# A change to a kernel

A Trainium2 kernel in Tile. Each change is traced through the code before it is run; then its result is given, and at the end why.

## The inputs

From the reference program:

~~~python
D_MODEL = 1024
BATCH = 1
SEQ = 512
DEPTH = 1
N_MEM = 256
Q_BLOCK = 128
RMS_EPS = 1e-6
NEG_INF = -1e30
ROPE_THETA = 10000.0
POS_OFFSET_MAX = 1024
DIFF_HEADS = 8
DIFF_HALF_DIM = 32
DIFF_V_DIM = 2 * DIFF_HALF_DIM
DIFF_QK_WIDTH = DIFF_HEADS * 2 * DIFF_HALF_DIM
DIFF_WIDTH = DIFF_HEADS * DIFF_V_DIM
MLA_HEADS = 8
MLA_Q_RANK = 256
MLA_KV_RANK = 128
MLA_NOPE_DIM = 64
MLA_ROPE_DIM = 32
MLA_QK_DIM = MLA_NOPE_DIM + MLA_ROPE_DIM
MLA_V_DIM = 64
MLA_WIDTH = MLA_HEADS * MLA_V_DIM
MIX_WIDTH = DIFF_WIDTH + MLA_WIDTH
IN_SPLITS = (DIFF_QK_WIDTH,
             2 * DIFF_QK_WIDTH,
             2 * DIFF_QK_WIDTH + DIFF_WIDTH,
             2 * DIFF_QK_WIDTH + DIFF_WIDTH + MLA_Q_RANK,
             2 * DIFF_QK_WIDTH + DIFF_WIDTH + MLA_Q_RANK + MLA_KV_RANK)
IN_PROJ_WIDTH = IN_SPLITS[-1] + MLA_ROPE_DIM
MEM_HEADS = 4
MEM_HEAD_DIM = 128
MEM_WIDTH = MEM_HEADS * MEM_HEAD_DIM
N_GROUPS = 4
EXPERTS_PER_GROUP = 8
N_EXPERTS = N_GROUPS * EXPERTS_PER_GROUP
def setup_inputs(seed=0):
    out = dict(first_inputs(seed))
    for name, value in second_inputs(seed + 1).items():
        if name != "x":
            out[name + "_2"] = value
    return out
def setup_inputs(seed=0):
    import zlib
    import numpy as np
    out = dict(_drawn_inputs(seed))
    spreads = {}
    factors = {'diff_lambda_q2': 3.245,
     'diff_lambda_k2': 7.009,
     'norm_cross_g': 8.0,
     'norm_mem_g': 5.101,
     'b_group_router': 5.846,
     'b_expert_router': 3.158,
     'ln_mix_2': 3.029,
     'ln_ffn_2': 2.937,
     'ln_mem_2': 8.0,
     'gdn_norm_2': 5.245,
     'swa_sinks_2': 35.524,
     'ln_kv_2': 8.0}
    for name, (base, spread) in spreads.items():
        noise = np.random.default_rng([zlib.crc32(name.encode()), seed]).standard_normal(out[name].shape)
        drawn = base * np.exp(spread * noise) if base else spread * noise
        out[name] = jnp.asarray(drawn.astype(out[name].dtype))
    for name, factor in factors.items():
        out[name] = (out[name] * factor).astype(out[name].dtype)
    return out
~~~

## The kernel

This version passes the check below. Parts that the changes do not touch are left out, as marked.

~~~python
from contextlib import ExitStack
import numpy as np
import concourse.bass as bass
import concourse.tile as tile
# ... lines 5 to 10 stand in the diff
AX = mybir.AxisListType.X
PSUM = bass.MemoryType.PSUM
P = 128
# ... lines 14 to 19 stand in the diff
HI=0
HS=0
GPOS=2
GG="z0:g2:4"
NB1=0
XE="-"
MSEQ="v0 p1 h0 r0 v1 h1 p2 h2 c0 h3 c1 p3 h4 h5 k1 k0 n0 m0 h6 m1 h7 m2"
PQ=(0,4)
NB0=3
QP=6
BKBG=3
BKG=3
BA=2
BBT=3
BQGT=3
BVB=2
BSZ=2
BPAD=3
GL=5
XTRA=0
RB=8
EB=4
FB=4
SB3=7
PB=3
GSEQ="a0 z0 i0 v0 a1 s0 a2 i1 i2 v1 z1 s1 a3 v2 z2 s2 i3 a4 v3 z3 s3 i4 v4 a5 z4 s4 v5 i5 z5 m0 m1 s5 t0"
SB=2
LAG=2
QB=3
SEQ="m0 m1 q0 k t0 t1 a0 q1 t2 a1 q2 a2 q3 t3 a3 q4 a4 q5 a5"
NW=3
NH=3
MH=2
EPS = 1e-6
def _kc(w):
    k, n = w.shape
    return w.reshape(k // P, P, n).transpose(1, 0, 2)
def _units(w, ncol):
    a = _kc(w)
    n = w.shape[1] // ncol
# ... lines 60 to 65 left out
class Cols:
    def __init__(self):
        self.parts, self.off, self.n = [], {}, 0
    def add(self, name, a):
        a = np.asarray(a)
        if a.ndim == 1:
            a = a[:, None]
        assert a.shape[0] == P, (name, a.shape)
        self.off[name] = (self.n, a.shape[1])
        self.parts.append(a.astype(np.float32, copy=False))
        self.n += a.shape[1]
    def get(self):
        return np.ascontiguousarray(np.concatenate(self.parts, 1))
def _inv_freq(theta, dim):
    e = -np.arange(0, dim, 2, dtype=np.float32) / np.float32(dim)
# ... lines 81 to 85 left out
def constants():
# ... lines 87 to 89 left out
    c.add("ident", np.eye(P))
# ... lines 91 to 114 left out
    c.add("half", np.stack([r < 64, r >= 64], 1))
# ... lines 116 to 119 left out
    c.add("last", np.broadcast_to((r == P - 1)[:, None], (P, P)))
# ... lines 121 to 128 left out
        same = (r[:, None] // (2 * s)) == (r[None, :] // (2 * s))
# ... lines 130 to 143 left out
def pack(inp):
# ... lines 145 to 154 left out
    sm = smalls(g)
# ... lines 156 to 178 left out
    gu = np.concatenate([wg, wu], 2).reshape(16, 2, 4, 2, P, 512).transpose(0, 2, 4, 1, 3, 5)
# ... lines 180 to 191 left out
    for l in range(2):
# ... lines 193 to 199 left out
        gu = g["w_gate_up_2"][l]
        o[f"w_gu{l}"] = _units(np.concatenate(
            [gu.reshape(D, 2, 22, P).transpose(0, 2, 1, 3).reshape(D, 5632)], 1), P)
        dn = g["w_down_2"][l].reshape(2, 11, P, 8, P).transpose(0, 3, 2, 1, 4)
        o[f"w_dn{l}"] = np.ascontiguousarray(dn.reshape(16, P, 11 * P))
    w = g["swa_w_q_2"][0]
    qs = w[:, :768].reshape(D, 12, 64)
    o["w_swa"] = _units(np.concatenate([qs[:, order].reshape(D, 768), w[:, 768:]], 1), P)
# ... lines 208 to 212 left out
def smalls(g):
# ... lines 214 to 222 left out
    for l in range(2):
        s.add(f"ln_mix_2{l}", _fm(g["ln_mix_2"][l]))
        s.add(f"ln_ffn_2{l}", _fm(g["ln_ffn_2"][l]))
# ... lines 226 to 231 left out
class K:
    def __init__(self, tc, d, sm_off, phases=None, dbg=None):
        self.tc, self.nc, self.d = tc, tc.nc, d
        self.sm_off = sm_off
# ... lines 236 to 242 left out
    def on(self, ph):
        return self.phases is None or ph in self.phases
# ... lines 245 to 247 left out
    def cst(self, name, lo=0, hi=None):
        ph, o, n = self.cst_off[name]
        hi = n if hi is None else hi
        return self.cst_t[ph][:, o + lo:o + hi]
    def cst_load(self, pool, ph):
        src = self.d["cst_" + ph]
        self.cst_t[ph] = pool.tile([P, src.shape[1]], F32, name="cst_" + ph)
        self.nc.sync.dma_start(self.cst_t[ph], src)
    def sm(self, name, lo=0, hi=None):
        o, n = self.sm_off[name]
        hi = n if hi is None else hi
        return self.sm_t[:, o + lo:o + hi]
    def room(self, st, *, raw, parts):
        old = getattr(self, "rings", {k: [] for k in ("raw", "hi", "lo")})
        new = {}
        for k in old:
            n = raw if k == "raw" else parts
            p = [st.enter_context(self.tc.tile_pool(name=f"w{k}{len(old[k])}", bufs=n))] if n else []
            new[k] = old[k] + p * n
        self.rings, self.turn = new, {k: 0 for k in new}
        def back():
            self.rings, self.turn = old, {k: 0 for k in old}
        st.callback(back)
    def all_raw(self, st):
        old = self.rings
        r = [old[k] for k in ("raw", "hi", "lo")]
        self.rings = {"raw": sum(r, [])}
        self.turn = {"raw": 0}
        def back():
            self.rings, self.turn = old, {k: 0 for k in old}
        st.callback(back)
# ... lines 279 to 286 left out
    def ahead(self):
        if self.pre and len(self.pend) < NPRE // 2:
            old = self.rings, self.turn
            self.rings, self.turn = {"raw": [self.pre] * NPRE}, {"raw": 0}
            with self.tc.issue_after(self.last_load):
                self.pend.append(self.fetch(self.order.pop(0), 2)[0])
            self.rings, self.turn = old
    def piece(self, kind, dt):
        r = self.rings[kind]
        self.turn[kind] += 1
        return r[(self.turn[kind] - 1) % len(r)].tile([P, 1024], dt, name=kind, tag="w")
    def fetch(self, ap, kper):
        n = ap.shape[-1] // kper
        per = min(kper, 1024 // n)
        if kper % per and kper // per == 1:
            per = -(-kper // 2)
        tiles = []
        for c in range(0, kper, per):
            f = (min(c + per, kper) - c) * n
            t = self.piece("raw", F32)[:, :f]
            self.last_load = self.nc.sync.dma_start(t, ap[:, c * n:c * n + f]).ins
            tiles.append(t)
        return tiles, n, per
    def parts(self, raw):
        tiles, n, per = raw
        out = []
        for t in tiles:
            f = t.shape[1]
            hi, lo = (self.piece(k, F32R)[:, :f] for k in ("hi", "lo"))
            self.split(hi, lo, t, eng=self.lo_eng)
            out.append((hi, lo))
        def at(c, a, b):
            o = (c % per) * n
            return [t[:, o + a:o + b] for t in out[c // per]]
        return at
    def load(self, src, i, kper):
        return self.parts(self.early.pop(0) if self.early else self.fetch(src[i], kper))
    def mm3(self, ps, a, b, first, last):
        mm = self.nc.tensor.matmul
        mm(ps, a[0], b[0], start=first, stop=False)
        mm(ps, a[0], b[1], start=False, stop=False)
        mm(ps, a[1], b[0], start=False, stop=last)
    def split(self, hi, lo, src, scale=None, eng=None):
        nc = self.nc
        if scale is None:
            nc.scalar.activation(hi, src, AF.Copy)
            (eng or nc.vector).tensor_tensor(lo, src, hi.bitcast(F32), OP.subtract)
# ... lines 334 to 339 stand in the diff
        t = self.tiny.tile([P, 32], F32, name="rp", tag=tag)
        nc.vector.tensor_scalar(t[:, :n], sums, scale, EPS, op0=OP.mult, op1=OP.add)
        nc.gpsimd.tensor_tensor(out, t[:, :n], self.mhalf[:, :n], OP.pow)
    def stats(self, chunks, dim, tmp, ntok=T, bank=None, both=False):
        nc = self.nc
        acc = None
        for i, c in enumerate(chunks):
            s = tmp("sqt")[:, :ntok]
            if both and i % 2:
                nc.vector.tensor_tensor(s, c, c, OP.mult)
            else:
                nc.scalar.activation(s, c, AF.Square)
            if acc is None:
# ... lines 353 to 358 stand in the diff
            m = nc.tensor.matmul(ps[:, t:t + 1], acc[:, t * P:(t + 1) * P], self.ones[:, 0:1], start=True, stop=True)
        self.gates = [m.ins]
        rt = self.stat.tile([P, 4], F32, name="rt", tag="rt")[:, :nt]
        self.rpow(rt, ps[:, :nt], 1.0 / dim)
        pb = ps if bank else self.pmm.tile([P, T], F32, name="stb", tag="mm")
        bc = self.stat.tile([P, T], F32, name="rbc", tag="rbc")[:, :ntok]
        self.rows_of(bc, rt, pb)
        return rt, bc
    def rows_of(self, bc, rt, ps):
        nt = rt.shape[1]
        for t in range(nt):
            m = self.nc.tensor.matmul(ps[:, t * P:(t + 1) * P], rt[:, t:t + 1].to_broadcast([P, P]), self.cst("ident"),
                                      start=True, stop=True)
        self.gates.append(m.ins)
        self.rows_done = self.nc.vector.tensor_copy(bc, ps[:, :nt * P]).ins
    def two_norms(self, g1, g2, bank, pool):
        nc = self.nc
        V = nc.vector
        gg = pool.tile([P, 8, 3], F32, name="gg")
        V.tensor_tensor(gg[:, :, 0], self.sm(g1), self.sm(g2), OP.mult)
        V.tensor_tensor(gg[:, :, 1], self.sm(g1), self.sm(g1), OP.mult)
        V.memset(gg[:, :, 2], 1.0)
        hs = self.norm_split(lambda c: gg[:, c, 0:1], [int(k) for k in XE if k != "-"])
        sums = [bank.tile([P, T], F32, name=f"sum{t}", tag=f"sum{t}") for t in range(4)]
        for c in range(8):
            s = self.sq.tile([P, T], F32, name="sqt", tag="sq")
            nc.scalar.activation(s, self.x[c], AF.Square)
            for t in range(4):
                m = nc.tensor.matmul(sums[t][:, 0:2], s[:, t * P:(t + 1) * P], gg[:, c, 1:3], start=c == 0, stop=c == 7)
        r1, rt = pool.tile([P, 4], F32, name="r1"), self.stat.tile([P, 4], F32, name="rt", tag="rt")
        u = self.tiny.tile([P, 32], F32, name="rp", tag="rp")
        for t in range(4):
            V.tensor_scalar(u[:, t:t + 1], sums[t][:, 1:2], 1.0 / D, EPS, op0=OP.mult, op1=OP.add)
        nc.gpsimd.tensor_tensor(r1, u[:, 0:4], self.mhalf[:, 0:4], OP.pow)
        for t in range(4):
            V.scalar_tensor_tensor(u[:, 4 + t:5 + t], sums[t][:, 0:1], 1.0, r1[:, t:t + 1], op0=OP.mult, op1=OP.mult)
        V.tensor_tensor(u[:, 4:8], u[:, 4:8], r1, OP.mult)
        self.rpow(rt, u[:, 4:8], 1.0 / D)
        V.tensor_tensor(rt, rt, r1, OP.mult)
        rbc = self.stat.tile([P, T], F32, name="rbc", tag="rbc")
        rows = lambda: bank.tile([P, T], F32, name="stp", tag="mm")
        self.gates, self.nblk = [m.ins], NB1
        self.rows_of(rbc, rt, rows())
        r1bc = pool.tile([P, T], F32, name="r1bc")
        self.rows_of(r1bc, r1, rows())
        return hs, rt, rbc, r1bc
    def norm_split(self, gname, pool=()):
        gain = gname if callable(gname) else lambda c: self.sm(gname, c, c + 1)
        hs = []
        for c in range(8):
            if c % 4 == 0:
                hi, lo = self.half()
            self.split(hi[:, c % 4], lo[:, c % 4], self.x[c], gain(c), self.nc.gpsimd if c in pool else None)
            hs.append((hi[:, c % 4], lo[:, c % 4]))
        return hs
    def start(self, gname, both=False):
        hs = self.norm_split(gname)
        with self.tc.tile_pool(name="pst", bufs=1, space=PSUM) as q:
            r = (hs,) + self.xstats(q, both)
        self.nblk = 0
        return r
    def xstats(self, bank=None, both=False):
        return self.stats(self.x, D, lambda n: self.sq.tile([P, T], F32, name=n, tag="sq"), bank=bank, both=both)
    def half(self):
        return (self.xs.tile([P, 4, T], F32R, name="xh", tag="xh"), self.xs.tile([P, 4, T], F32R, name="xl", tag="xl"))
    def blk(self, w, j, hs, n=T, gate=None, late=0, bank=None):
        ps = bank or self.pmm.tile([P, T], F32, name="mmp", tag="mm")
        kc = len(hs)
        self.nblk += 1
        for c in range(kc):
            with ExitStack() as st:
                if gate and c >= late:
                    st.enter_context(self.tc.issue_after(gate))
                if self.nblk == 2:
                    st.enter_context(self.tc.issue_after(self.gates[c * 2 // kc]))
                self.mm3(ps[:, :n], w(c, j * P, (j + 1) * P), hs[c], c == 0, c == kc - 1)
        return ps[:, :n]
    def proj(self, src, j, hs, n=T, bank=None, gate=None, late=0):
        return self.blk(self.load(src, j, len(hs)), 0, hs, n, bank=bank, gate=gate, late=late)
    def few(self, w, hs, pool):
        nc = self.nc
        raw = self.fetch(w[0], 8)[0][0].rearrange("p (k n) -> p k n", k=8)
        st = self.piece("hi", F32R).rearrange("p (k n) -> p k n", k=8)
        self.split(st[:, :, 0:64], st[:, :, 64:128], raw)
        ps = self.pmm.tile([P, T], F32, name="mmp", tag="mm")
        for c in range(8):
            for k in range(2):
                nc.tensor.matmul(ps, st[:, c], hs[c][k], start=c + k == 0, stop=c == 7 and k == 1)
        o = pool.tile([P, T], F32, name="fewo", tag="fewo")
        nc.scalar.activation(o, ps, AF.Copy)
        pt = self.pmm.tile([P, T], F32, name="mmp", tag="mm")
        for t in range(4):
            nc.tensor.matmul(pt[:, t * 64:(t + 1) * 64], o[:, t * P:(t + 1) * P], self.cst("i2"), start=True, stop=True)
        return pt[:, 0:256].rearrange("p (a b) -> p a b", a=4)
    def out_proj(self, src, hs):
        for c in range(8):
            ps = self.proj(src, c, hs)
            self.nc.vector.tensor_tensor(self.x[c], ps, self.x[c], OP.add)
    def build(self):
        tc, nc, d = self.tc, self.nc, self.d
        with ExitStack() as st:
            e = lambda **k: st.enter_context(tc.tile_pool(**k))
            self.cp = e(name="const", bufs=1)
            self.stat = e(name="stat", bufs=2)
            self.tiny = e(name="tiny", bufs=3)
            self.xp = e(name="xp", bufs=8)
            self.xs = e(name="xs", bufs=3)
            self.room(st, raw=NW, parts=NH)
            self.sq = e(name="sq", bufs=3)
            self.pmm = e(name="pmm", bufs=2, space=PSUM)
# ... lines 469 to 476 left out
            nc.scalar.activation(cp.tile([P, 32], F32, name="warm"), self.mhalf, AF.Square)
            self.sm_t = cp.tile([P, d["sm"].shape[1]], F32, name="smt")
            nc.sync.dma_start(self.sm_t, d["sm"])
            for c in range(8):
                t = self.xp.tile([P, T], F32, name="x", tag="x")
                nc.sync.dma_start(t, d["xT"][:, c])
                self.x.append(t)
                if self.on("mix") and c in (0, 3):
                    self.early.append(self.fetch(d["w_qk"][0 if c == 0 else 4], 8))
            self.cst_load(cp, "all")
            dp = e(name="kvd", bufs=1, space=bass.MemoryType.DRAM)
# ... lines 488 to 519 left out
    def last_norm(self, gname):
        nc = self.nc
        tmp = lambda n: self.sq.tile([P, T], F32, name=n, tag="sq")
        gain = lambda c: self.sm(gname, c, c + 1)
        out = [t.rearrange("p a (b t) -> p (a b) t", b=2).bitcast(F32) for t in self.half()]
        acc = tmp("acc")
# ... lines 526 to 532 left out
        def write(half, bc):
            o, ts = out[half], slice(half * 256, half * 256 + 256)
            for c in range(8):
                if c in (1, 3):
                    nc.gpsimd.tensor_tensor(o[:, c], self.x[c][:, ts], bc, OP.mult)
                else:
                    nc.vector.scalar_tensor_tensor(o[:, c], self.x[c][:, ts], gain(c), bc, op0=OP.mult, op1=OP.mult)
                if c % 2:
                    (nc.sync if c % 4 > 1 else nc.scalar).dma_start(self.d["out"][:, c - 1:c + 1, ts], o[:, c - 1:c + 1])
        with self.tc.tile_pool(name="pst", bufs=2, space=PSUM) as q:
            for t0 in (0, 256):
                ts = slice(t0, t0 + 256)
                a = acc[:, ts]
                for c in (6, 7):
                    s = tmp("sqt")[:, ts]
                    nc.vector.tensor_tensor(s, self.x[c][:, ts], self.x[c][:, ts], OP.mult)
                    nc.vector.tensor_tensor(a, a, s, OP.add)
                ps = q.tile([P, T], F32, name="stp", tag="mm")
                for t in range(2):
                    m = nc.tensor.matmul(ps[:, t:t + 1], a[:, t * P:(t + 1) * P], self.ones[:, 0:1], start=True, stop=True)
                rt = self.stat.tile([P, 4], F32, name="rt", tag="rt")[:, 0:2]
                self.rpow(rt, ps[:, 0:2], 1.0 / D)
                bc = self.stat.tile([P, T], F32, name="rbc", tag="rbc")[:, 0:256]
                self.rows_of(bc, rt, ps[:, 256:512])
                if t0 == 0:
                    write(0, bc)
                    yield m.ins
                else:
                    write(1, bc)
    def mem_load(self, src, gname):
        nc = self.nc
        raw = [t[:, i * 256:i * 256 + 256] for t in self.fetch(src.rearrange("p a b -> p (a b)"), 8)[0] for i in range(4)]
        hi, lo = self.half()
        hi = hi.rearrange("p a (b t) -> p (a b) t", b=2)
        lo = lo.rearrange("p a (b t) -> p (a b) t", b=2)
        hs = []
        for c in range(8):
            self.split(hi[:, c], lo[:, c], raw[c], self.sm(gname, c, c + 1))
            hs.append((hi[:, c], lo[:, c]))
        rt, bc = self.stats(raw, D,
                            lambda n: self.sq.tile([P, T], F32, name=n, tag="sq"), ntok=256)
        return hs, rt, bc
    def mem_keys(self, m, wk, n, dst):
        nc = self.nc
        hs, rt, bc = m
        for j in range(0, n // P, 2):
            t = self.sq.tile([P, T], F32, name="mk", tag="sq")
            for i in range(2):
                ps = self.proj(wk, j + i, hs, 256)
                nc.vector.tensor_tensor(t[:, i * 256:i * 256 + 256], ps, bc, OP.mult)
            nc.sync.dma_start(dst[0][:, j * 256:j * 256 + 512], t)
    def mem_values(self, m, wv, n, dst):
        hs, rt, bc = m
        out = [self.sq.tile([P, T], F32, name="mv", tag="sq")[:, :n] for t in range(2)]
        for u in range(n // 256):
            self.tok_proj(out, wv, hs, rt, u)
        for t in range(2):
            self.nc.sync.dma_start(dst[1][:, t * n:t * n + n], out[t])
    def mem_kv(self, src, pool, n):
        t = pool.tile([P, 2, 2 * n], F32, name="memkv")
        for k in range(2):
            self.nc.sync.dma_start(t[:, k], src[k])
        return t[:, 0].rearrange("p (a b) -> p a b", b=256), t[:, 1].rearrange("p (a b) -> p a b", b=n)
    def mem_attn(self, q, kv, dh, mh, ml, wk, ps_s, ps_t, ps_o, part=range(4)):
# ... lines 597 to 599 left out
        for t in part:
            ts = slice(t * P, (t + 1) * P)
            po = ps_o.tile([P, 512], F32, name="po", tag="po")
            for pr in range(2):
                hh = (2 * pr, 2 * pr + 1) if dh == P else (pr, pr + 2)
                ps = ps_s.tile([P, 512], F32, name="sc", tag="sc").rearrange("p (a b) -> p a b", a=2)
                mn = self.tiny.tile([P, 4], F32, name="mn", tag="mn")
                sm = self.tiny.tile([P, 4], F32, name="sm", tag="sm")
                ex = wk.tile([P, 2, 256], F32, name="mex", tag="mex")
# ... lines 609 to 611 left out
                nc.vector.tensor_reduce(mn[:, 0:2], ps, AX, OP.min)
                for a in range(2):
                    nc.scalar.activation(ex[:, a], ps[:, a], AF.Exp, bias=mn[:, a:a + 1], scale=-1.0,
                                         accum_out=sm[:, a:a + 1])
                nc.vector.reciprocal(sm[:, 2:4], sm[:, 0:2])
                for a in range(2):
                    nc.vector.tensor_scalar(ex[:, a], ex[:, a], sm[:, 2 + a:3 + a], None, op0=OP.mult)
                pt = ps_t.tile([P, 512], F32, name="pt", tag="pt")
                for a in range(2):
                    for k in range(2):
                        i = 2 * a + k
                        nc.tensor.transpose(pt[:, i * P:(i + 1) * P], ex[:, a, k * P:(k + 1) * P], self.cst("ident"))
                pT = wk.tile([P, 512], F32, name="pT", tag="pT")
                nc.scalar.activation(pT, pt, AF.Copy)
# ... lines 626 to 629 left out
                        i = 2 * a + k
                        nc.tensor.matmul(po[r0:r0 + dh, c * P:(c + 1) * P], vt[:, k, h * dh:(h + 1) * dh],
                                         pT[:, i * P:(i + 1) * P], start=k == 0, stop=k == 1)
            self.split(mh[:, :, ts], ml[:, :, ts], po[:, :nch * P].rearrange("p (c t) -> p c t", c=nch))
    def cross(self):
        tc, nc, d = self.tc, self.nc, self.d
        with ExitStack() as st:
            e = lambda **k: st.enter_context(tc.tile_pool(**k))
            self.room(st, raw=1, parts=1)
            mp = e(name="crp", bufs=1)
            wk = e(name="crw", bufs=2)
            ps_s = e(name="ps_s", bufs=2, space=PSUM)
            ps_t = e(name="ps_t", bufs=2, space=PSUM)
            ps_o = e(name="ps_o", bufs=1, space=PSUM)
            if self.phases and not self.on("mix"):
                m = self.mem_load(d["memT"], "norm_mem_g")
                self.mem_keys(m, d["w_mem_k"], 512, self.kv1d)
                self.mem_values(m, d["w_mem_v"], 512, self.kv1d)
            kv = self.mem_kv(self.kv1d, mp, 512)
            hs, rt, bc = self.start("norm_cross_g")
            q = []
            for j in range(4):
                ps = self.proj(d["w_mem_q"], j, hs)
                self.ahead()
                t = mp.tile([P, T], F32, name=f"mq{j}")
                nc.vector.scalar_tensor_tensor(t, ps, -(128.0 ** -0.5), bc, op0=OP.mult, op1=OP.mult)
                q.append(t)
            mh, ml = self.half()
            self.mem_attn(q, kv, 128, mh, ml, wk, ps_s, ps_t, ps_o)
            hs = [(mh[:, c], ml[:, c]) for c in range(4)]
            for u in range(4):
                w = self.load(d["w_mem_o"], u, 4)
                self.ahead()
                for j in range(2):
                    ps = self.blk(w, j, hs)
                    c = 2 * u + j
# ... lines 666 to 704 stand in the diff
                        for k in range(2):
                            add(w[k], last[k], t, 256, gate, 0 if k else GL)
                        gate = next(end, None)
    def mem_kv2(self):
        d = self.d
        m = self.mem_load(d["mem2T"], "ln_mem_2")
        for l in range(2):
            self.mem_keys(m, d[f"w_mem_k2{l}"], 256, self.kv2d[l])
            self.mem_values(m, d[f"w_mem_v2{l}"], 256, self.kv2d[l])
    def gdn(self):
        tc, nc, d = self.tc, self.nc, self.d
        with ExitStack() as st:
            e = lambda **k: st.enter_context(tc.tile_pool(**k))
            gp = e(name="gdp", bufs=1)
            dp = e(name="gdx", bufs=1, space=bass.MemoryType.DRAM)
            xd = dp.tile([8, P, T], F32, name="xd")
            with tc.tile_pool(name="pst", bufs=1, space=PSUM) as q:
                hs, rt, rbc, r1bc = self.two_norms("norm_final_g", "ln_mix_20", q, gp)
            for c in range(8):
                nc.sync.dma_start(xd[c], self.x[c])
            wk = e(name="gdw", bufs=2)
            p1 = e(name="gp1", bufs=2, space=PSUM)
            p2 = e(name="gp2", bufs=1, space=PSUM)
            p3 = e(name="gp3", bufs=1, space=PSUM)
            bank1 = lambda name: p1.tile([P, 512], F32, name=name, tag="g1")
            v3 = lambda t: t.rearrange("p (a b) -> p a b", a=4)
            F = lambda name, bufs=2: wk.tile([P, 512], F32, name=name, tag=name, bufs=bufs)
            R = lambda name: self.xp.tile([P, 512], F32, name=name, tag="x")
            I = self.cst("ident")
            self.cst_load(gp, "gdn")
            kv2 = self.mem_kv(self.kv2d[0], gp, 256)
            two = lambda ap: ap.unsqueeze(1).to_broadcast([P, 2, P])
            rows = gp.tile([P, 12], F32, name="rows2")
            nc.scalar.dma_start(rows, d["rows2"][:, 0:12].to_broadcast([P, 12]))
            pba = self.few(d["w_gdn_ba"], hs, gp)
            G = lambda name: gp.tile([P, 4, 6], F32, name=name)
# ... lines 741 to 746 left out
            nc.vector.tensor_tensor(ba, pba[:, :, 0:12], rt.unsqueeze(2).to_broadcast([P, 4, 12]), OP.mult)
            mark = {}
            genes = {g.split(":")[0]: g.split(":")[1:] for g in GG.split()}
            def gate_of(k, h):
                g = genes.get(f"{k}{h}")
                return dict(gate=mark[g[0]], late=int(g[1])) if g and g[0] in mark else {}
            def gates():
                nc.vector.tensor_scalar(beta, ba[:, :, 0:6], -80.0, None, op0=OP.max)
                nc.scalar.activation(beta, beta, AF.Exp, scale=-1.0)
# ... lines 756 to 758 left out
                nc.vector.tensor_scalar(hgain, self.sm("gdn_norm_2"), 0.5, None, op0=OP.mult)
                xx = G("xx")
                nc.vector.tensor_tensor(xx, ba[:, :, 6:12], rows[:, 0:6].unsqueeze(1).to_broadcast([P, 4, 6]), OP.add)
                u, s, s2, g = G("uu"), G("ss"), G("s2"), G("gg")
                nc.scalar.activation(u, xx, AF.Abs)
                nc.scalar.activation(u, u, AF.Exp, scale=-1.0)
# ... lines 765 to 777 left out
                nc.vector.scalar_tensor_tensor(g, g, -1.0, ea.unsqueeze(1).to_broadcast([P, 4, 6]), op0=OP.mult, op1=OP.mult)
                ps = bank1("gc")
                m1 = nc.tensor.matmul(ps[:, 0:24], self.cst("triu"), g.rearrange("p a b -> p (a b)"), start=True, stop=True)
                nc.vector.tensor_copy(f2(gc), ps[:, 0:24])
                m2 = nc.tensor.matmul(ps[:, 32:56], self.cst("last"), f2(gc), start=True, stop=True)
                nc.scalar.activation(f2(egl), ps[:, 32:56], AF.Exp)
                nc.vector.tensor_tensor(f2(kgs), ps[:, 32:56], f2(gc), OP.subtract)
# ... lines 785 to 788 left out
                at = [part[:, :, k].rearrange("p h t -> p t h") for k in range(3)]
                nc.vector.tensor_copy(at[0], gc)
                nc.vector.tensor_tensor(rest, gc, at[0].bitcast(F32), OP.subtract)
                nc.vector.tensor_copy(at[1], rest)
                nc.vector.tensor_tensor(at[2], rest, at[1].bitcast(F32), OP.subtract)
# ... lines 794 to 799 left out
                nc.vector.tensor_copy(head3, self.cst("head3")[0:18])
            def bcol(ap):
                return ap.unsqueeze(2).to_broadcast([P, 4, P])
            def conv(ps, blk):
                pad = wk.tile([P, T + 4], F32, name="pad", tag="pad", bufs=BPAD)
# ... lines 805 to 807 left out
                o = self.sm("conv", blk * 4, blk * 4 + 4)
                nc.scalar.activation(y, pad[:, 4:], AF.Copy, scale=o[:, 3:4])
# ... lines 810 to 812 left out
            def silu2(y, t):
                nc.scalar.activation(t, y, AF.Tanh, scale=0.5)
                nc.vector.scalar_tensor_tensor(y, t, 1.0, y, op0=OP.add, op1=OP.mult)
                return y
            def tposes(src, bank):
                pt = bank("tp")
                for t in range(4):
                    nc.tensor.transpose(pt[:, t * P:(t + 1) * P], src[:, t * P:(t + 1) * P], I)
                return pt
            def quads(bank, name, lhs, rhs):
                pq = bank(name)
# ... lines 824 to 827 left out
            def prepare(h):
                w = lambda j: self.proj(d["w_gdn"], 4 * h + j, hs, **gate_of("qk"[j], h))
                small = lambda name, n=4: wk.tile([P, n], F32, name=name, tag=name, bufs=3)
# ... lines 831 to 835 left out
                sq = R("ysq")
# ... lines 837 to 860 left out
                pb = bank1("pb")
# ... lines 862 to 869 left out
                pg = quads(bank1, "pg", kT, kT)
# ... lines 871 to 877 left out
                pg = quads(bank1, "pg", kT, qT)
                BT = F("BT", BBT)
# ... lines 880 to 888 left out
            def gate(h):
# ... lines 890 to 893 left out
            def invert(h, A, Dg):
                room = lambda name, n, bufs=1: wk.tile([P, n], F32, name=name, tag=f"{name}{h % 2}", bufs=bufs)
                bank = lambda name: p2.tile([P, 512], F32, name=name, tag=f"g2{h % 2}")
# ... lines 897 to 904 left out
                X = wk.tile([P, 256], F32, name="X", tag="X", bufs=1)
# ... lines 906 to 931 left out
                inv = T0
                for lv in range(3, 7):
# ... lines 934 to 940 left out
                    split = lambda t: t.rearrange("p (g two s) -> p g two s", two=2, s=s)
# ... lines 942 to 951 left out
                    if lv < 6:
                        inv = tposes(U, bank)
# ... lines 954 to 958 left out
            def solve(h, U, kbg, vb):
# ... lines 960 to 965 left out
                pu = p2.tile([P, 512], F32, name="pu", tag=f"g2{h % 2}")
# ... lines 967 to 971 left out
            def scan(h, wT, uu, kg, qgT, BT, eq, sz, mh, ml):
                S = None
                sm = lambda name: wk.tile([P, P], F32, name=name, tag=name)
                for n in range(4):
                    ts = slice(n * P, (n + 1) * P)
                    pa = p3.tile([P, 512], F32, name="pa", tag="pa")
                    pb = p3.tile([P, 512], F32, name="pb", tag="pb")
# ... lines 979 to 998 left out
                    sq, on, fm = sm("osq"), sm("on"), sm("fm")
# ... lines 1000 to 1015 left out
                def tile(self, shape, dt, name, tag):
                    return bank1(name)
            class Ring:
                def tile(self, shape, dt, name, tag):
                    t = R(name)
                    return t if len(shape) == 2 else t.rearrange("p (a b) -> p a b", a=shape[1])
            class BankO:
                def tile(self, shape, dt, name, tag):
                    return self_.pmm.tile([P, 512], F32, name=name, tag="mm")
# ... lines 1025 to 1032 left out
            tail.append(gp.tile([P, T], F32R, name="mixt"))
# ... lines 1034 to 1036 left out
            for w in GSEQ.split():
# ... lines 1038 to 1045 left out
                if k == "s":
                    _, kbg, kg, qgT, BT, _, eq, _ = hd[h]
# ... lines 1048 to 1060 left out
    def swa_tables(self, pool):
        nc = self.nc
        B = lambda name, dt=F32: self.sq.tile([P, T], dt, name=name, tag="sq")
# ... lines 1064 to 1075 left out
    def swa(self):
        tc, nc, d = self.tc, self.nc, self.d
        V = nc.vector
        hs, rt, rbc = self.start("ln_mix_21")
        with ExitStack() as st:
            e = lambda **k: st.enter_context(tc.tile_pool(**k))
            gp = e(name="swp", bufs=1)
            rp = e(name="swr", bufs=RB)
# ... lines 1084 to 1088 left out
            R = lambda name, dt=F32: rp.tile([P, 512], dt, name=name, tag="r")
# ... lines 1090 to 1124 left out
            def attend(c, q):
                po = ps_o.tile([P, 512], F32, name="po", tag="po")
                mn = self.tiny.tile([P, 2, 4], F32, name="mns", tag="mns")
                sm = self.tiny.tile([P, 2, 4], F32, name="sms", tag="sms")
                sk = self.tiny.tile([P, 2, 4], F32, name="sks", tag="sks")
                for n0 in range(0, 4, 2):
                    pTs = []
                    for a in range(2):
# ... lines 1133 to 1137 left out
                        pt = ps_t.tile([P, 512], F32, name="pt", tag="pt").rearrange("p (a b) -> p a b", a=2)
                        both = slice(n0, n0 + 2)
                        w = [(min(n, 1) + 1) * P for n in (n0, n0 + 1)]
                        for i in range(2):
# ... lines 1142 to 1146 left out
                            nc.scalar.activation(ex[:, i, :nk], ex[:, i, :nk], AF.Exp, bias=mn[:, a, n:n + 1], scale=-1.0,
                                                 accum_out=sm[:, a, n:n + 1])
# ... lines 1149 to 1171 left out
            def late():
                if tail:
                    c, po = tail.pop()
                    hi, lo, i = mix[c]
# ... lines 1176 to 1184 left out
                def tile(self, shape, dt, name, tag):
                    t = R(name)
                    return t if len(shape) == 2 else t.rearrange("p (a b) -> p a b", a=shape[1])
# ... lines 1188 to 1199 left out
    def moe(self):
        tc, nc, d = self.tc, self.nc, self.d
        with ExitStack() as st:
# ... lines 1203 to 1214 left out
            with ExitStack() as s2:
# ... lines 1216 to 1220 left out
                rt, rbc = self.xstats()
# ... lines 1222 to 1235 left out
                def bc(ap, n):
# ... lines 1237 to 1318 left out
            last = len(self.rings["raw"])
# ... lines 1320 to 1336 left out
            def gather(q):
# ... lines 1338 to 1343 left out
                for c in range(0, 8, 2):
                    pgt = self.pmm.tile([P, 512], F32, name="pgt", tag="mm")
# ... lines 1346 to 1365 left out
            def gate_up(p, xg, ms):
# ... lines 1367 to 1373 left out
                sg = sw.tile([P, 256], F32, name="sg", tag="sg")
# ... lines 1375 to 1378 left out
            def down(p, sg):
                ph = p_h.tile([P, 2, P], F32, name="ph", tag="ph")
                for k in range(2):
                    nc.tensor.transpose(ph[:, k], sg[:, k * P:(k + 1) * P], I)
                act = sw.tile([P, 2, P], F32, name="act", tag="act")
                nc.scalar.activation(act, ph, AF.Copy)
                py = p_y.tile([P, 1024], F32, name="py", tag="py")
                for k in range(2):
                    w = weights()
                    for hf in range(2):
                        both(py[:, 512 * hf:512 * hf + 512], act[:, k], w, 512 * hf, k == 0, k == 1)
                return py
# ... lines 1391 to 1399 left out
            sg = gate_up(0, *g)
            for q in range(8):
# ... lines 1402 to 1408 left out
                for a in range(2):
# ... lines 1410 to 1413 left out
                    if p < 15:
                        sg = gate_up(p + 1, *g)
# ... lines 1416 to 1418 left out
    def overflow(self, flag, posm, wt, hs, rbc):
# ... lines 1420 to 1422 left out
        with tc.If(mx >= 64), ExitStack() as st:
# ... lines 1424 to 1435 left out
                nc.tensor.transpose(pw[0:32, t * P:(t + 1) * P], wo[:, t], self.cst("ident"))
# ... lines 1437 to 1440 left out
            with tc.For_i(0, 16, 1) as pi:
              for b in range(2):
                nc.sync.dma_start(wb, wdp[bass.ds(pi, 1), b].to_broadcast([P, T]))
                pr = [p4.tile([P, 512], F32, name=f"ovp{i}", tag=f"ovp{i}") for i in range(4)]
                for u in range(4):
                    gu = wp.tile([P, 2, 512], F32, name="ovg", tag="ovg")
# ... lines 1447 to 1452 left out
                dn = wp.tile([P, 2, 1024], F32, name="ovd", tag="ovd")
# ... lines 1454 to 1493 left out
    def mix(self):
        tc, nc, d = self.tc, self.nc, self.d
        V = nc.vector
        I = self.cst("ident")
        hs, rt, rbc = self.start("norm_mix_g", both=True)
        self.nblk = NB0
        with ExitStack() as st:
# ... lines 1501 to 1507 left out
            wk = e(name="mixw", bufs=2)
# ... lines 1509 to 1515 left out
            B = lambda name: self.sq.tile([P, T], F32, name=name, tag="sq")
            Y = lambda name, n: self.tiny.tile([P, n], F32, name=name, tag=name)
# ... lines 1518 to 1525 left out
            D = lambda name: qp.tile([P, 2, T], F32R, name=name, tag="qk")
            def pair(c):
                dr = dp.tile([2, 4, 96, T], F32R, name="qkd", tag="qkd")
                for x, slots in ((0, (0, 0, 1)), (1, (0, 1, 0))):
                    t = qk(c + 4 * x)
                    two = [self.sq.tile([P, T], F32R, name="qks", tag="sq") for k in range(2)]
# ... lines 1532 to 1548 left out
            late = st.enter_context(ExitStack())
# ... lines 1550 to 1596 left out
            def latent_norms():
                _, bq = self.stats(cq, 256, B)
# ... lines 1599 to 1608 left out
            def attend(h):
                c, a = divmod(h, 2)
                if a == 0:
                    ons[c] = wk.tile([P, 4, P], F32, name="on", tag="on", bufs=1)
# ... lines 1613 to 1616 left out
                mn, sm = Y("mnd", 8), Y("smd", 8)
                for i in range(4):
# ... lines 1619 to 1629 left out
                    for m in range(2):
                        nc.scalar.activation(es[m], es[m], AF.Exp, bias=mi[:, m:m + 1], scale=-slope,
                                             accum_out=sm[:, 4 * m + i:4 * m + i + 1])
# ... lines 1633 to 1637 left out
                sq = wk.tile([P, 256], F32, name="osq", tag="osq", bufs=1)
# ... lines 1639 to 1647 left out
                    pt = ps_t.tile([P, 512], F32, name="pt", tag="pt")
# ... lines 1649 to 1700 left out
            for c in range(4):
                qk = [nxt, heads(2 * c + 1)]
                po = ps_o.tile([P, 512], F32, name="po", tag="po")
                mn, sm = Y("mnm", 8), Y("smm", 8)
# ... lines 1705 to 1734 left out
            _, bc = self.stats(oa, 512, B)
# ... lines 1736 to 1750 left out
        pt = ps_t.tile([P, 512], F32, name="pt", tag="pt")
        for k in range(nk):
            nc.tensor.transpose(pt[:, k * P:(k + 1) * P], p[:, k * P:(k + 1) * P], self.cst("ident"))
# ... lines 1754 to 1779 left out
~~~

## The check

Each version is built for the chip and then run in the instruction-level simulator with its race detector on. The run must end, and the outputs must be finite and agree with the reference within bounds. A version can fail by a data race, a semaphore race, a deadlock, NaN or inf, wrong values, a read of memory that it has not written, or a refusal by the build. The simulator fills memory that was never written with NaN and refuses most reads of bytes that still belong to an earlier tile. Tile gives a tile its slot at its first write; tiles of one tag take their slots in the order in which the code first writes them, while other ready work may be reordered; a deadlock over slots is found when the kernel is built.

## Change 1, to the kernel above

~~~diff
--- before.py
+++ after.py
@@ -5,6 +5,8 @@
 from concourse import mybir
 F32 = mybir.dt.float32
 F32R = mybir.dt.float32r
+F16 = mybir.dt.float16
+BF16 = mybir.dt.bfloat16
 I32 = mybir.dt.int32
 AF = mybir.ActivationFunctionType
 OP = mybir.AluOpType
@@ -14,6 +16,8 @@
 T = 512
 D = 1024
 BIG = 1e30
+MAGIC = float(0x5f3759df + (15 << 23))
+EXPO = 0x7f800000
 PEND=6
 NPRE=8
 MP=0
@@ -334,6 +338,133 @@
         else:
             nc.scalar.activation(hi, src, AF.Copy, scale=scale)
             (eng or nc.vector).scalar_tensor_tensor(lo, src, scale, hi.bitcast(F32), op0=OP.mult, op1=OP.subtract)
+    def fp16_room(self, st):
+        old = self.rings
+        r = [old[k] for k in ("raw", "hi", "lo")]
+        r = sum(r, [])
+        n = -(-len(r) * 5 // 9)
+        self.rings, self.turn = {"raw": r[:n], "h16": r[n:]}, {"raw": 0, "h16": 0}
+        self.mt = st.enter_context(self.tc.tile_pool(name="mt", bufs=2))
+        self.pmag = st.enter_context(self.tc.tile_pool(name="pmag", bufs=2, space=PSUM))
+        def back():
+            self.rings, self.turn = old, {k: 0 for k in old}
+        st.callback(back)
+    def squares(self, out, src, junk=None):
+        junk = self.junk[:, :src.shape[-1]] if junk is None else junk
+        with self.nc.allow_low_precision(reason="a bound's power of two"):
+            self.nc.scalar.activation(junk, src, AF.Square, accum_out=out)
+    def pow2(self, sums, groups, inv_of=None, late=None):
+        nc, V = self.nc, self.nc.vector
+        n = len(groups)
+        ps = self.pmag.tile([P, 8], F32, name="mag", tag="mag")[:, :n]
+        for j, (a, b) in enumerate(groups):
+            for k in range(a, b):
+                nc.tensor.matmul(ps[:, j:j + 1], self.ones16, sums[:, k:k + 1], start=k == a, stop=k == b - 1)
+        s = self.mt.tile([P, 8], I32, name="mags", tag="mags", bufs=8)
+        V.tensor_scalar(s[:, :n], ps.bitcast(I32), 1, None, op0=OP.logical_shift_right)
+        V.tensor_scalar(s[:, :n], s[:, :n], -1.0, MAGIC, op0=OP.mult, op1=OP.add)
+        V.tensor_scalar(s[:, :n], s[:, :n], EXPO, None, op0=OP.bitwise_and)
+        V.tensor_scalar(s[:, 4:4 + n], s[:, :n], -1.0, float(254 << 23) if inv_of is None else inv_of,
+                        op0=OP.mult, op1=OP.add)
+        return s[:, :n].bitcast(F32), s[:, 4:4 + n].bitcast(F32)
+    def split16(self, hi, lo, src, scale):
+        nc = self.nc
+        nc.scalar.activation(hi, src, AF.Copy, scale=scale)
+        nc.vector.scalar_tensor_tensor(lo, src, scale, hi, op0=OP.mult, op1=OP.subtract)
+    def plan(self, pieces, xk):
+        self.todo, self.ready, self.xk = list(pieces), [], xk
+    def prep(self):
+        group = self.todo.pop(0)
+        raws = [self.fetch(ap, kper) for ap, kper in group]
+        n = sum(len(r[0]) for r in raws)
+        sums = self.mt.tile([P, 4], BF16, name="wsum", tag="wsum", bufs=8)
+        k, groups = 0, []
+        for tiles, _, _ in raws:
+            for i, t in enumerate(tiles):
+                self.squares(sums[:, k + i:k + i + 1], t)
+            groups.append((k, k + len(tiles)))
+            k += len(tiles)
+        s, inv = self.pow2(sums, groups, self.xk)
+        for j, r in enumerate(raws):
+            self.ready.append((r, s[:, j:j + 1], inv[:, j:j + 1]))
+    def next16(self):
+        held = lambda: sum(len(r[0][0]) for r in self.ready)
+        size = lambda: sum(-(-ap.shape[-1] // 1024) for ap, _ in self.todo[0])
+        while self.todo and (not self.ready or held() + size() <= len(self.rings["raw"])):
+            self.prep()
+        (tiles, n, per), s, inv = self.ready.pop(0)
+        out = []
+        for t in tiles:
+            f = t.shape[1]
+            r = self.rings["h16"]
+            self.turn["h16"] += 1
+            b = r[(self.turn["h16"] - 1) % len(r)].tile([P, 2, 1024], F16, name="h16", tag="w")
+            hi, lo = b[:, 0, :f], b[:, 1, :f]
+            self.split16(hi, lo, t, s)
+            out.append((hi, lo))
+        def at(c, a, b):
+            o = (c % per) * n
+            return [t[:, o + a:o + b] for t in out[c // per]]
+        return at, inv
+    def start16(self, gname):
+        nc, V = self.nc, self.nc.vector
+        sums = self.mt.tile([P, 9], F32, name="xsum", tag="xsum", bufs=1)
+        s16 = self.mt.tile([P, 1], BF16, name="xsum16", tag="xsum16", bufs=1)
+        acc = None
+        for c in range(8):
+            t = self.sq.tile([P, T], F32, name="sqt", tag="sq")
+            nc.scalar.activation(t, self.x[c], AF.Square, accum_out=sums[:, c:c + 1])
+            if acc is None:
+                acc = t
+            else:
+                (V if c == 7 else nc.gpsimd).tensor_tensor(acc, acc, t, OP.add)
+        with nc.allow_low_precision(reason="a bound's power of two"):
+            V.tensor_reduce(s16, sums[:, 0:8], AX, OP.add)
+        s, inv = self.pow2(s16, [(0, 1)])
+        o, _ = self.gain_off[gname]
+        sg = self.mt.tile([P, 8], F32, name="sg16", tag="sg16", bufs=2)
+        V.tensor_scalar(sg, self.gnorm[:, o:o + 8], s, None, op0=OP.mult)
+        hs = []
+        for c in range(8):
+            if c % 4 == 0:
+                hi, lo = self.half16()
+            self.split16(hi[:, c % 4], lo[:, c % 4], self.x[c], sg[:, c:c + 1])
+            hs.append((hi[:, c % 4], lo[:, c % 4]))
+        xk = self.mt.tile([P, 1], F32, name="xk", tag="xk", bufs=2)
+        V.tensor_tensor(inv, inv, self.ginv[:, self.gains.index(gname):self.gains.index(gname) + 1], OP.mult)
+        V.tensor_scalar(xk, inv.bitcast(I32), float(127 << 23), None, op0=OP.add)
+        with self.tc.tile_pool(name="pst", bufs=1, space=PSUM) as q:
+            rt, bc = self.norm_of(acc, T, D, q)
+        return hs, rt, bc, xk
+    def half16(self):
+        return (self.xs.tile([P, 4, T], F16, name="xh16", tag="xh"), self.xs.tile([P, 4, T], F16, name="xl16", tag="xl"))
+    def gain_scales(self, pool, names):
+        nc, V = self.nc, self.nc.vector
+        self.gains, n = names, len(names)
+        self.gain_off = {}
+        tot = sum(self.sm_off[g][1] for g in names)
+        self.gnorm = pool.tile([P, tot], F32, name="gnorm")
+        self.ginv = pool.tile([P, n], F32, name="ginv")
+        m = self.tiny.tile([P, 32], F32, name="rp", tag="rp")
+        for i, g in enumerate(names):
+            V.tensor_reduce(m[:, i:i + 1], self.sm(g), AX, OP.max, apply_absolute_value=True)
+        r = pool.tile([P, n], I32, name="grec")
+        with self.tc.tile_pool(name="pgs", bufs=1, space=PSUM) as q:
+            pt = q.tile([P, T], F32, name="pgt", tag="a")
+            nc.tensor.transpose(pt[:n, 0:P], m[:, 0:n], self.cst("ident"))
+            mm = pool.tile([n, 1], F32, name="gmax")
+            V.tensor_reduce(mm, pt[:n, 0:P], AX, OP.max)
+            pb = q.tile([P, T], F32, name="pgb", tag="b")
+            nc.tensor.matmul(pb[:, 0:n], mm.to_broadcast([n, P]), self.cst("ident")[:n, :n], start=True, stop=True)
+            V.tensor_scalar(self.ginv, pb[:, 0:n], 1e-30, None, op0=OP.max)
+        V.tensor_scalar(self.ginv.bitcast(I32), self.ginv.bitcast(I32), EXPO, None, op0=OP.bitwise_and)
+        V.tensor_scalar(r, self.ginv.bitcast(I32), -1.0, float(254 << 23), op0=OP.mult, op1=OP.add)
+        o = 0
+        for i, g in enumerate(names):
+            k = self.sm_off[g][1]
+            V.tensor_scalar(self.gnorm[:, o:o + k], self.sm(g), r[:, i:i + 1].bitcast(F32), None, op0=OP.mult)
+            self.gain_off[g] = (o, k)
+            o += k
     def rpow(self, out, sums, scale, tag="rp"):
         nc = self.nc
         n = sums.shape[1]
@@ -353,6 +484,9 @@
                 acc = s
             else:
                 (nc.vector if i == len(chunks) - 1 else nc.gpsimd).tensor_tensor(acc, acc, s, OP.add)
+        return self.norm_of(acc, ntok, dim, bank)
+    def norm_of(self, acc, ntok, dim, bank=None):
+        nc = self.nc
         nt = ntok // P
         ps = (bank or self.pmm).tile([P, T], F32, name="stp", tag="mm")
         for t in range(nt):
@@ -666,39 +800,59 @@
                     nc.vector.tensor_tensor(self.x[c], ps, self.x[c], OP.add)
     def ffn(self, l, mid=None, end=None):
         tc, nc, d = self.tc, self.nc, self.d
-        hs, rt, bc = self.start(f"ln_ffn_2{l}")
+        V = nc.vector
         with ExitStack() as st:
             e = lambda **k: st.enter_context(tc.tile_pool(**k))
-            ah = e(name="ah", bufs=13)
-            al = e(name="al", bufs=13)
-            wk = e(name="fw", bufs=2)
             if end:
                 self.room(st, raw=0, parts=1)
+            self.fp16_room(st)
+            fc = e(name="fc", bufs=1)
+            self.ones16 = fc.tile([P, P], BF16, name="ones16")
+            nc.gpsimd.memset(self.ones16, 1.0)
+            self.junk = fc.tile([P, 1024], BF16, name="junk")
+            self.gain_scales(fc, [f"ln_ffn_2{l}"])
+            hs, rt, bc, xk = self.start16(f"ln_ffn_2{l}")
+            ap = e(name="fa", bufs=12)
+            ah = e(name="ah", bufs=12)
+            wk = e(name="fw", bufs=2)
+            gu, dn = d[f"w_gu{l}"], d[f"w_dn{l}"]
             for half in range(2):
                 if half and mid:
                     mid()
+                self.plan([[(gu[2 * (half * 11 + j) + k], 8) for k in range(2)] for j in range(11)], xk)
                 act = []
+                sums = self.mt.tile([P, 11], F32, name="asum", tag="asum", bufs=2)
                 for j in range(11):
-                    pg = self.proj(d[f"w_gu{l}"], 2 * (half * 11 + j), hs)
-                    pu = self.proj(d[f"w_gu{l}"], 2 * (half * 11 + j) + 1, hs)
+                    w, ig = self.next16()
+                    pg = self.blk(w, 0, hs)
+                    w, iu = self.next16()
+                    pu = self.blk(w, 0, hs)
                     g = wk.tile([P, T], F32, name="g", tag="g")
-                    nc.vector.tensor_tensor(g, pg, bc, OP.mult)
+                    V.scalar_tensor_tensor(g, pg, ig, bc, op0=OP.mult, op1=OP.mult)
                     nc.scalar.activation(g, g, AF.Silu)
                     nc.gpsimd.tensor_tensor(g, g, bc, OP.mult)
-                    a = wk.tile([P, T], F32, name="a", tag="a")
-                    nc.vector.tensor_tensor(a, pu, g, OP.mult)
-                    hi = ah.tile([P, T], F32R, name="ahi", tag="ahi")
-                    lo = al.tile([P, T], F32R, name="alo", tag="alo")
-                    self.split(hi, lo, a)
-                    act.append((hi, lo))
-                down = lambda c: self.load(d[f"w_dn{l}"], half * 8 + c, 11)
+                    a = ap.tile([P, T], F32, name="a", tag="a")
+                    V.scalar_tensor_tensor(a, pu, iu, g, op0=OP.mult, op1=OP.mult)
+                    self.squares(sums[:, j:j + 1], a)
+                    act.append(a)
+                s16 = self.mt.tile([P, 1], BF16, name="asum16", tag="asum16", bufs=2)
+                with nc.allow_low_precision(reason="a bound's power of two"):
+                    V.tensor_reduce(s16, sums, AX, OP.add)
+                sa, ia = self.pow2(s16, [(0, 1)])
+                ak = self.mt.tile([P, 1], F32, name="ak", tag="ak", bufs=2)
+                V.tensor_scalar(ak, ia.bitcast(I32), float(127 << 23), None, op0=OP.add)
+                for j in range(11):
+                    t = ah.tile([P, 2, T], F16, name="ahl", tag="ahl")
+                    self.split16(t[:, 0], t[:, 1], act[j], sa)
+                    act[j] = (t[:, 0], t[:, 1])
+                self.plan([[(dn[half * 8 + c], 11)] for c in range(8)], ak)
                 def add(w, c, t=0, n=T, gate=None, late=0):
-                    ps = self.blk(w, 0, [[p[:, t:t + n] for p in a] for a in act], n, gate, late)
-                    nc.vector.tensor_tensor(self.x[c][:, t:t + n], ps, self.x[c][:, t:t + n], OP.add)
+                    ps = self.blk(w[0], 0, [[p[:, t:t + n] for p in a] for a in act], n, gate, late)
+                    V.scalar_tensor_tensor(self.x[c][:, t:t + n], ps, w[1], self.x[c][:, t:t + n], op0=OP.mult, op1=OP.add)
                 last = (6, 7) if half and end else ()
                 for c in range(8 - len(last)):
-                    add(down(c), c)
-                w = [down(c) for c in last]
+                    add(self.next16(), c)
+                w = [self.next16() for c in last]
                 if last:
                     gate = None
                     for t in (0, 256):
~~~

### Trace

1. The hunks in order.
 - Dtypes F16 and BF16, and constants MAGIC and EXPO.
 - New helpers: `fp16_room` (ring lists "raw" and "h16", SBUF pool "mt", PSUM pool "pmag" of 2 banks), `squares`, `pow2` (tags mag and mags), `split16`, `plan`/`prep`/`next16`, `start16`, `half16` (tags xh, xl) and `gain_scales` (tag rp, PSUM pool "pgs").
 - `stats` is cut in two, with `norm_of` as its tail.
 - `ffn` moves to fp16 pairs, with pools fc, fa, ah and fw, and scaled evacuations.

2. `stats`/`norm_of`. The tail reads `nt`, `ps`, `dim`, `bank`, `ntok` and `nc`. `norm_of(self, acc, ntok, dim, bank=None)` receives or defines each of them. `both` and `tmp` are used only above the cut. `start16` calls `self.norm_of(acc, T, D, q)`, which matches the order. Closed.

3. Ring lists when `end` is absent. `room` appends `p * n`, n references to one pool of n buffers, so the lists are raw x3, hi x3, lo x3. `n = -(-9*5 // 9)` = 5, so "raw" is raw,raw,raw,hi,hi and "h16" is hi,lo,lo,lo. Pool hi serves both lists with 3 slots. An h16 tile is 2·1024·2 = 4096 bytes, equal to a raw tile of 1024·4. Can the sharing deadlock?

 First trips for gate/up, where each piece is one tile (n=128, per=8):
 - Call 1 preps 2 tiles, then 2+2<=5 preps 2 more, then 4+2>5 stops. It pops one and takes h16 position 0 (hi); hi then holds raw tile 3 and this tile, 2 of 3 slots.
 - Call 2 has held 3 and 3+2<=5, so raw turns 4 and 5 take position 4 (hi) and position 0 (raw). The old tile at position 0 had its `split16` emitted in call 1.
 - In a middle trip at most 5 consecutive raw turns are live, hence at most two in hi. Earlier h16 tiles already have their `blk` emitted, because `self.blk(w, 0, hs)` follows each `next16`.

 Every new tile therefore waits only on instructions that precede it in the code. Closed for gate/up.

4. Down pieces. 1408 columns give n=128, per=8; 11%8 is nonzero and 11//8 is 1, so per becomes 6 and the tiles hold 768 and 640 columns. `size` gives ceil(1408/1024) = 2, which agrees. With ring 5, two pieces are ready at most. `at(10,…)` indexes out[1] at offset 4·128 = 512 and ends at 640. Each piece takes 2 of the 4 h16 positions and `add` consumes it at once. Closed.

5. The `end` case. `room(raw=0, parts=1)` gives 3+4+4 = 11 entries, n = 7, so h16 is lo,lo,lo,lo3. `w = [self.next16() for c in last]` keeps two pieces, or 4 tiles, unread. Four consecutive turns land on four different positions: three slots in lo and one in lo3. They fit exactly, and earlier h16 tiles already have their readers emitted. Closed.

6. Left-over entries. `plan` overwrites `ready`. Gate/up pops 22 of 22 and down pops 8 of 8, so nothing is lost.

7. `mid()` runs while `rings` has no "hi" or "lo"; would it reach `parts`? The call site and the body passed as `mid` are left out. `mem_kv2` would hit the missing key. However, `gdn` already reads `self.kv2d[0]`, so that routine must run earlier if `gdn` comes before `ffn`. The printed lines show no fault; some risk stays.

8. Small tags. mags has 8 buffers. Live at once are at most 3 ready groups, those in use by pg/pu, and the activation's tile; the x tile's last reads (`sg`, `xk`) come early. wsum ends at its matmuls. fa holds 12 against 11 activations, and the first half's are read by `split16` before half 2 starts. ahl holds 12, whose readers are the first half's downs. Closed.

9. PSUM. pmm 2, pmag 2, pgs 2 (tags a and b, closed before `start16`), pst 1; the last norm's pool adds 2. The peak is 6 of 8. In `pow2` two groups write columns 0 and 1 of one bank, each with its own start. The groups run one after the other, and the Trainium skill's PSUM page states that such a start clears bits, not data, so column 0 stays readable. Closed.

10. SBUF. Removed: 26 tiles of 2 KiB, plus two tags of two, 60 KiB. Added: 24 + 24 + 4 + 2 KiB and small tiles, about 56 KiB. No growth to speak of.

11. Integer arithmetic. The VectorE computes in fp32, and the skill's VectorE page warns that integers are exact only below 2^24. `MAGIC - (bits>>1)` loses low bits, but `bitwise_and EXPO` then keeps only the exponent, so an error of some tens of units is harmless. MAGIC is 0x66b759df, below 2^31. The mask ops stand alone, and EXPO is itself exact in fp32. `254<<23 - s` and `xk` are multiples of 2^23 and exact. Does `xk` overflow int32? It is stored in an F32 tile, and only the difference returns to int32. The bits are inv_x + 127<<23 - s_w, the exponent of the product of the two inverses. A zero sum gives the finite scale 2^78. Closed.

12. fp16 range. s is a power of two at most about 2^15/norm. Gains divided by their maximum's power of two stay below 2, so only one element carrying the whole norm could overflow. Over 524288 values x sits near 2^15/724, about 45. A weight tile of 131072 values sits near 90. The lo part keeps about 11 further bits, so hi+lo rivals the earlier pairs. `inv` gets `ginv`, matching the gain's `r`. `pg*ig*bc`, `pu*iu*g` and `ps*w[1]+x` undo the scales once each. Closed.

13. `gain_scales` with n=1. `m[:, 0:1]` is written by the reduce, transposed into pt[:1, 0:128], reduced to a [1,1] tile, broadcast as a [1,128] stationary operand against ident[:1,:1], and lands on [P,1]. Only written cells are read. gnorm has 8 columns and `o` is 0. Closed.

14. Operands. `split16` mixes F32 source and F16 `hi` on VectorE, with a per-partition F32 scale from the bitcast tile; all are in SBUF. GpSimd gets only the memset, the SBUF adds of squares, the product by `bc` and `pow`; no PSUM. fp16 meets fp16 and bf16 meets bf16 in matmuls. The bf16 `accum_out` and reduces stand inside `allow_low_precision`. `junk` is written in order by ScalarE and never read; Tile orders those writes. `squares(sums[:, j:j+1], a)` fills all 11 columns before the reduce.

15. `start16` does not reset `nblk`. `blk` uses the gates only when it equals 2; after the earlier blocks the count is past that. Only an ordering hint vanishes; data dependences are still tracked by Tile. In `start16`, `acc` holds one of three sq buffers while t rotates through the other two. Closed.

16. Weighing. No certain fault was found. The riskiest new access is the h16 tile in the pool that raw tiles also use. It is closed by `held() + size() <= len(self.rings["raw"])` together with the `blk` after each `next16`. What remains is the unseen `mid` under the replaced rings, and builder acceptance of the bf16 accumulator. The forecast is a pass.

Verdict before the run: it passes the check (chance of passing: 76 in 100).

### Result

The version passed the check.

## Why change 1 passed

A near version deadlocked:

~~~text
DeadlockException: Deadlock detected!
Tile h16_11379 (needed by I-11380, InstActivation from kernel.py::373) is waiting for a slot of tag 'w' of pool 'whi0' (bufs=3); all of that tag's slots are held by raw_11293, raw_11364, raw_11366.
Tile raw_11534 (needed by I-11535, InstDMACopy from kernel.py::312) is waiting for a slot of tag 'w' of pool 'wraw0' (bufs=3); all of that tag's slots are held by raw_11420, raw_11422, raw_11476.
Tile h16_11494 (needed by I-11495, InstActivation from kernel.py::373) is waiting for a slot of tag 'w' of pool 'wlo0' (bufs=3); all of that tag's slots are held by h16_11382, h16_11435, h16_11438.
[cut]
~~~

From that version to this one:

~~~diff
--- before.py
+++ after.py
@@ -19,5 +19,4 @@
 MAGIC = float(0x5f3759df + (15 << 23))
 EXPO = 0x7f800000
-AHEAD = 2
 PEND=6
 NPRE=8
@@ -390,5 +389,7 @@
             self.ready.append((r, s[:, j:j + 1], inv[:, j:j + 1]))
     def next16(self):
-        while self.todo and len(self.ready) < AHEAD + 1:
+        held = lambda: sum(len(r[0][0]) for r in self.ready)
+        size = lambda: sum(-(-ap.shape[-1] // 1024) for ap, _ in self.todo[0])
+        while self.todo and (not self.ready or held() + size() <= len(self.rings["raw"])):
             self.prep()
         (tiles, n, per), s, inv = self.ready.pop(0)
~~~

The easiest place to break is the pool "hi": `fp16_room` gives two of its three slots' turns to "raw" and one to "h16" (raw,raw,raw,hi,hi and hi,lo,lo,lo). A raw tile is freed only after `split16` reads it, and `split16` first needs an h16 slot.

A down piece is two tiles (768 and 640 columns). The near version's `len(self.ready) < AHEAD + 1` counts pieces: three are fetched before the first is popped, six tiles on a list of five. Six turns starting at the second hi entry visit hi, raw, raw, raw, hi, hi. The message fits: 'whi0' is held by raw_11293, raw_11364 and raw_11366, and h16_11379 waits there. Likely raw_11293 is the oldest piece's first tile and h16_11379 the place it must be split into; the message does not name that pair. Gate/up pieces are one tile, at most four held, so the old bound was safe there.

The passing version counts tiles: `held() + size() <= len(self.rings["raw"])`. With 2 held it fetches 2; with 4 held, 4+2 > 5 stops it. At most two hi entries are then unsplit, so the h16 turn finds a slot. The rule comes from the code and the message. The near build gave no program.

The trace in hindsight. The forecast was right. Steps 3 and 4 decided it: they walked the shared pool slot by slot, found the two-tile down pieces, and closed both on the tile-counting condition, the line that the near version lacked. Step 5 counted slots for the `end` case, where the seven raw entries and the four h16 entries share no pool. Step 7 rested on a left-out body passed as `mid` and on a guess about the order of `gdn` and `ffn`; step 15's claim that the count is past 2 also depends on callers not printed. The pass settles for the simulator the doubts about `mid` under the replaced rings and the builder's acceptance of the bf16 accumulator; a chip was not run.

To carry over. When a prefetch loop shares a pool between staged input and the converted output that frees it, bound the look-ahead in tiles against the ring's entries, and test it on the piece that takes the most tiles.
